# A change to a kernel

A Trainium2 kernel in raw Bass. Each change is traced through the code before it is run; then its result is given, and at the end why.

## The inputs

From the reference program:

~~~python
D_MODEL = 1024
BATCH = 1
SEQ = 256
DEPTH = 2
N_EVEN = (DEPTH + 1) // 2
N_ODD = DEPTH // 2
EPS = 1e-6
GLA_HEADS = 4
GLA_DK = 64
GLA_DV = 128
GLA_RANK = 16
GLA_TAU = 16.0
GLA_CHUNK = 64
GLA_QK = GLA_HEADS * GLA_DK
GLA_V = GLA_HEADS * GLA_DV
SWA_HEADS = 8
SWA_KV_HEADS = 2
SWA_HEAD_DIM = 64
SWA_GROUP = SWA_HEADS // SWA_KV_HEADS
WINDOW = 128
SWA_BLOCK = 128
SWA_Q = SWA_HEADS * SWA_HEAD_DIM
SWA_KV = SWA_KV_HEADS * SWA_HEAD_DIM
N_BUCKETS = 32
MAX_DISTANCE = 128
IN_SPLITS = (GLA_QK, GLA_QK, GLA_V, GLA_V, GLA_RANK, SWA_Q, SWA_KV, SWA_KV)
IN_COLS = GLA_QK + GLA_QK + GLA_V + GLA_V + GLA_RANK + SWA_Q + SWA_KV + SWA_KV
MIX_OUT = GLA_V + SWA_Q
POOL_WINDOWS = (2, 4, 8, 16)
POOL_GROUP = D_MODEL // 4
D_FF = 4 * D_MODEL
DEPTH_2 = 1
PLE_DIM = 256
MOBA_HEADS = 8
MOBA_HEAD_DIM = D_MODEL // 16
MOBA_WIDTH = MOBA_HEADS * MOBA_HEAD_DIM
MOBA_BLOCK = 256
MOBA_TOPK = 3
MOBA_Q_CHUNK = 64
RET_HEADS = 4
RET_HEAD_DIM = D_MODEL // 8
RET_CHUNK = 256
def setup_inputs(seed=0):
    out = dict(first_inputs(seed))
    for name, value in second_inputs(seed + 1).items():
        if name != "x":
            out[name + "_2"] = value
    return out
def setup_inputs(seed=0):
    import zlib
    import numpy as np
    out = dict(_drawn_inputs(seed))
    spreads = {}
    factors = {'gla_b_gate': 6.075,
     'gla_norm_w': 5.666,
     'attn_sinks': 8.0,
     'attn_norm_2': 3.161,
     'ret_norm_2': 7.448,
     'ffn_norm_2': 11.904,
     'conv_b_2': 31.371,
     'ple_norm_2': 200.0,
     'final_norm_2': 23.822,
     'p_2': 8.0,
     'w_ple_2': 8.0,
     'w_ple_gate_2': 8.0}
    for name, (base, spread) in spreads.items():
        noise = np.random.default_rng([zlib.crc32(name.encode()), seed]).standard_normal(out[name].shape)
        drawn = base * np.exp(spread * noise) if base else spread * noise
        out[name] = __import__('jax').numpy.asarray(drawn.astype(out[name].dtype))
    for name, factor in factors.items():
        out[name] = (out[name] * factor).astype(out[name].dtype)
    return out
~~~

## The kernel

This version passes the check below. Parts that the changes do not touch are left out, as marked.

~~~python
from contextlib import ExitStack
import concourse.bass as bass
from concourse import mybir
P = 128
F32 = mybir.dt.float32
F32R = mybir.dt.float32r
I32 = mybir.dt.int32
ALU = mybir.AluOpType
ACT = mybir.ActivationFunctionType
AX_X = mybir.AxisListType.X
S = 256
D = 1024
DT = D // P
COLS = 256
# ... lines 15 to 19 left out
EPS = 1e-6
GN_EPS = 1e-5
def first_block(t):
# ... lines 23 to 29 stand in the diff
    return max(e for e in range(f) if ADA_SLOT[e] == ADA_SLOT[f] and e not in ADA_EARLY) + 1
HEADS_GLA = 4
HEADS = 8
NEG = -1e30
HANKEL = 384
POOL_PAD = 16
N_ATTN, N_OUT = 0, 9
# ... lines 37 to 43 left out
C_ID, C_ANTI, C_HOT, C_MASK, C_DIST, C_DECAY, C_CNT = 0, 128, 256, 384, 512, 768, 1792
C_ALL = C_CNT + 4 * POOL_PAD
V_NORM, V_ADAB, V_FINAL, V_ATTN2, V_FFN2, V_PLE2, V_FINAL2 = 0, 32, 128, 136, 144, 152, 160
V_RET, V_PSCALE, V_CONVB, V_GLAW, V_BGATE, V_CONVW, V_C = 168, 172, 180, 202, 203, 205, 271
V_ALL = 279
# ... lines 49 to 53 left out
class Chain:
    def __init__(self, eng, sem):
        self.eng, self.sem, self.count, self.looped = eng, sem, 0, 0
    def __call__(self, ins):
        self.count += 1
        ins.then_inc(self.sem, 1)
        self.eng.wait_ge(self.sem, self.looped + self.count)
def build(nc, x, c, norm_w, ada_w, ada_b, attn_w_in, gla_w_gate, gla_b_gate, gla_norm_w, attn_sinks,
# ... lines 62 to 64 left out
    scratch = nc.dram_tensor("bias_rows", [HEADS, HANKEL], F32)
    def k_major(w):
        return w.rearrange("(t p) n -> p t n", p=P)
    w_in = k_major(attn_w_in[0])
# ... lines 69 to 79 left out
    ATTN_COLS = (2064, 1552, 0, 256, 1808, 512, 768, 1024, 1280)
    GLR_COL = 1536
    ctx = ExitStack()
    with ctx:
        def sb(name, shape, dt=F32, scope=ctx):
            return scope.enter_context(nc.sbuf_tensor(name, shape, dt))
        def sem(name):
            return ctx.enter_context(nc.semaphore(name))
# ... lines 88 to 96 left out
        X = sb("X", [P, DT, S])
        h_hi = sb("h_hi", [P, DT, S], F32R)
        h_lo = sb("h_lo", [P, DT, S], F32R)
        HN = [sb(f"HN{s}", [P, 2, S]) for s in range(2)]
# ... lines 101 to 103 left out
        rstd = sb("rstd", [P, S])
# ... lines 105 to 108 left out
        C = sb("C", [P, C_DECAY + 4 * POOL_PAD])
        V = sb("V", [P, V_ALL])
        c_silu = sb("c_silu", [P, DT])
        c_tmp = sb("c_tmp", [P, DT])
# ... lines 113 to 118 stand in the diff
        t_ln, t_rstd, t_ms, t_rstd7 = (sb(n, [P, 2]) for n in ("t_ln", "t_rstd", "t_ms", "t_rstd7"))
        tok_sq = sb("tok_sq", [P, 2, 4])
        with ExitStack() as att:
            MIX = sb("MIX", [P, DT, S], F32, att)
            BIAS = sb("BIAS", [P, HEADS, S], F32, att)
            Q4 = sb("Q4", [P, 4, S], F32, att)
            K4 = sb("K4", [P, 4, S], F32, att)
            V4 = sb("V4", [P, 2, 512], F32, att)
            SS = sb("SS", [P, 2, 2, S], F32, att)
            PR = sb("PR", [P, 2, 2, S], F32, att)
            PT = sb("PT", [P, 2, 4, P], F32, att)
            stat = sb("stat", [P, 2, 8], F32, att)
            sinks = sb("sinks", [P, HEADS], F32, att)
            wide = sb("wide", [P, 8, 512], F32, att)
            GV = sb("GV", [P, 2, 512], F32, att)
            GG = sb("GG", [P, 4, S], F32, att)
            GE = sb("GE", [P, 4, S], F32, att)
# ... lines 136 to 142 left out
            rb = sb("rb", [32, HEADS], F32, att)
# ... lines 144 to 160 left out
        p_rows, p_hi, p_lo, ple = HN[0], e_hi[:, 0:2, :], e_lo[:, 0:2, :], e_rest
        SG = HN
# ... lines 163 to 169 stand in the diff
            wide[:, n, :].rearrange("p (t s) -> p t s", t=2) for n in range(8))
        RQ, RK, RG, RT = (
# ... lines 172 to 177 stand in the diff
        ident, anti = C[:, C_ID:C_ID + P], C[:, C_ANTI:C_ANTI + P]
        chunk_mask = C[:, C_MASK:C_MASK + P].bitcast(I32)
        C_CNT_AT = C_DECAY
        KET = wide[:, 3, :].rearrange("p (a s) -> p a s", a=4)
        AM = wide[:, 6:8, :].rearrange("p k (h s) -> p k h s", h=4)
# ... lines 183 to 191 left out
        def halves(bank):
            return bank[:, :].rearrange("p (t s) -> p t s", t=2)
        def sems(*names):
            return [sem(n) for n in names]
        c_in, consts_in, vecs_in, x_in, small_in, glr_in, table_out, table_in, decay_in, p_in, out_done = sems(
            "c_in", "consts_in", "vecs_in", "x_in", "small_in", "glr_in", "table_out", "table_in", "decay_in",
# ... lines 198 to 204 stand in the diff
        a_free = sems(*(f"a_free{n}" for n in range(4)))
        down_half, down_free0, down_free1 = sems("down_half", "down_free0", "down_free1")
        dve_step, act_step, pe_step = sems("dve_step", "act_step", "pe_step")
# ... lines 208 to 213 stand in the diff
            "g_split", "g_ready", "max_ready", "prob_ready", "prob_scaled", "mix_ready")
        z_ready, decay_ready, exp_ready, gla_ready, osq_ready, ors_ready = sems(
            "z_ready", "decay_ready", "exp_ready", "gla_ready", "osq_ready", "ors_ready")
        vt_ready, am_clear, st_first, gate_sigmoid = sems("vt_ready", "am_clear", "st_first", "gate_sigmoid")
        uhi_ready, u_ready, pool_normed, pool_shifted, pool_squared = sems(
            "uhi_ready", "u_ready", "pool_normed", "pool_shifted", "pool_squared")
        conv_ready, gelu_ready, fhi_ready, f_ready = sems("conv_ready", "gelu_ready", "fhi_ready", "f_ready")
        e6_hi, e6_ready, x_ready = sems("e6_hi", "e6_ready", "x_ready")
        phi_ready, ple_done, token_ms, token_rstd, rows_dve, rows_act = sems(
            "phi_ready", "ple_done", "token_ms", "token_rstd", "rows_dve", "rows_act")
        fin2_in, gate_half, row_ready, row_squared = sems("fin2_in", "gate_half", "row_ready", "row_squared")
# ... lines 225 to 233 left out
            if v >= 2:
                take(f"att_out{r}{v - 2}", 3)
# ... lines 236 to 250 stand in the diff
                  ("scale2", 3), ("ms2", 2), ("shift2", 3), ("gate2", 0), ("scale3a", 3),
                  ("scale3b", 2), ("shift3a", 0), ("shift3b", 1), ("ms3", 3), ("gate3a", 2), ("gate3b", 3),
# ... lines 253 to 256 left out
        take_each(*((f"rs{h}", h % 2) for h in range(4)))
        take_each(("ro0", 2), ("ro1", 3), ("rm0", 0), ("rm1", 1), ("rv0", 2), ("rv1", 3), ("ms6", 2),
                  ("rows0", 2), ("rows1", 3), ("rows2", 2), ("ms7", 3), ("rows3", 2))
        def bank_empty(pe, name):
            bank, before = USE[name]
            if before:
                pe.wait_ge(a_free[bank], before)
            return A[bank]
        def bank_done(name, ins):
            ins.then_inc(a_full[USE[name][0]], 1)
        def bank_full(eng, name):
            bank, before = USE[name]
            eng.wait_ge(a_full[bank], before + 1)
            return A[bank]
        def bank_read(name, ins):
            ins.then_inc(a_free[USE[name][0]], 1)
        def bank_was_read(eng, name):
            bank, before = USE[name]
            eng.wait_ge(a_free[bank], before + 1)
        PARTS = ("shift", "scale", "gate")
# ... lines 277 to 282 left out
        def _(sp):
            def load(n, src, i=0):
                if n >= RAW:
                    sp.wait_ge(lo_done, n - RAW + 1 + i * 4)
                sp.dma_start(raw[n % RAW][:, 0:k_tiles(n), :], src).then_inc(raw_full[n % RAW], 16)
# ... lines 288 to 294 stand in the diff
                at = 0
                for vec in (final_norm_w, attn_norm_2, ffn_norm_2, ple_norm_2, final_norm_2, ret_norm_2,
# ... lines 297 to 299 left out
                    rows.append((r, r.shape[0], 1, at))
                    at += r.shape[0]
# ... lines 302 to 322 stand in the diff
                for layer in range(2):
                    with sp.Fori(0, 4) as i:
                        for j in range(4):
                            load(N_UP[layer] + j, w_up1[layer][:, :, bass.ds(i * 4 * COLS + j * COLS, COLS)], i)
                    with sp.Fori(0, 4) as i:
                        for j in range(4):
                            load(N_DOWN[layer] + j,
# ... lines 330 to 332 left out
                for j in range(14):
                    load(N_IN2 + j, w_in2[:, :, j * COLS:(j + 1) * COLS])
                    if j == 4:
                        sp.wait_ge(h_ready, 4 * SPLIT["n5"] + 1)
                        sp.dma_start(DECAY, shape_consts[:, C_DECAY:C_CNT].rearrange(
                            "p (h s) -> p h s", h=4)).then_inc(decay_in, 16)
                    if j == 5:
                        sp.wait_ge(h_ready, 4 * SPLIT["n5"] + 4)
                        sp.dma_start(p_rows[:, :, :], p_2[0, 0].rearrange("(k p) d -> p k d", p=P)
                                     ).then_inc(p_in, 16)
                sp.wait_ge(lo_done, N_PLE - RAW + 1)
                sp.dma_start(raw[N_PLE % RAW][:, :, :].rearrange("p (k g) n -> p k (g n)", k=2), w_ple
                             ).then_inc(raw_full[N_PLE % RAW], 16)
# ... lines 346 to 354 left out
                sp.wait_ge(e6_ready, 4)
# ... lines 356 to 363 left out
                for k, done in ((1, rows_dve), (0, rows_act)):
                    sp.wait_ge(done, 1)
                    sp.dma_start(out[0, k * P:(k + 1) * P, :], orow[:, k, :]).then_inc(out_done, 16)
                sp.wait_ge(out_done, 32)
        @block.gpsimd
        def _(pool):
            def load(f, m, k, part):
                pool.dma_start(ada_raw[ADA_SLOT[f]][:, :], ada[m][:, k, part * D:(part + 1) * D]).then_inc(
# ... lines 372 to 377 stand in the diff
                    continue
                if f >= 9:
                    pool.wait_ge(ada_used, ada_before(f))
                load(f, 0, k, part)
            for f in range(ADA_B, ADA_C):
                pool.wait_ge(ada_used, ada_before(f))
                load(f, 1, (f - ADA_B) // 2, (SCALE, SHIFT)[f % 2])
# ... lines 385 to 391 left out
            THIRDS = (((1, GATE), (2, SCALE), (2, SHIFT)), ((2, GATE), (3, SCALE), (3, SHIFT)))
            for q, (m, part) in enumerate(THIRDS[0]):
                pool.wait_ge(ada_used, ada_before(ADA_C + q))
# ... lines 395 to 398 left out
            with pool.Fori(1, DT) as i:
                for q, (m, part) in enumerate(THIRDS[0]):
                    pool.wait_ge(ada_used, i * 3 + (ADA_C + q - 2))
                    load_at(ADA_C + q, m, part, i)
            with pool.Fori(0, DT) as i:
                for q, (m, part) in enumerate(THIRDS[1]):
                    pool.wait_ge(ada_used, i * 3 + (ADA_D + q - 2))
# ... lines 406 to 408 left out
            with pool.Fori(0, DT) as i:
                pool.wait_ge(ada_used, i + ADA_E)
                load_at(ADA_E, 3, GATE, i)
        @block.tensor
        def _(pe):
# ... lines 414 to 493 left out
            def turn_sums(m, name, blocks):
                part = PARTS.index(name)
                for half in range(2):
                    dst = bank_empty(pe, f"{name}{m}{'ab'[half]}")
                    pe.wait_ge(ada_used, blocks)
                    for t in range(4):
                        at = (4 * half + t) * P
                        last = pe.transpose(dst[:, t * P:(t + 1) * P], sums_of(m, part)[:, part, at:at + P],
                                            ident)
                    bank_done(f"{name}{m}{'ab'[half]}", last)
            def add_sums(m, name, blocks):
                part = PARTS.index(name)
# ... lines 506 to 514 left out
            def scores(r, v):
# ... lines 516 to 518 left out
                for e in range(2):
                    kt = hp if r else int(hp // 2 != e)
                    half = slice(64 * e, 64 * e + 64)
# ... lines 522 to 534 left out
            def weighted(r, w):
# ... lines 536 to 538 left out
                for e in range(2):
                    col = (2 * hp + e) * 64 if r else hp // 2 * 64
# ... lines 541 to 553 left out
            bank_done("c", pe.transpose(bank_empty(pe, "c")[:, 0:DT], vrows[0:DT, 3, :], C[0:DT, C_ID:C_ID + DT]))
            def turn_x(q):
                dst = bank_empty(pe, f"x{q}")
                for t in range(2):
                    for k in range(2):
# ... lines 559 to 578 stand in the diff
                for m in range(2):
                    last = pe.matmul(dst[:, 0:S], ones[:, :], pool_squares[q][:, m, :],
                                     start=q == 0 and m == 0, stop=q == 3 and m == 1)
            bank_done("ms0", last)
            turn_sums(0, "scale", DT)
# ... lines 584 to 592 left out
            for t in range(DT):
                last = product(dst[0:16, 0:S], g_hi[:, t, :], g_lo[:, t, :], h_hi[:, t, :], h_lo[:, t, :],
                               t == 0, t == DT - 1)
            bank_done("glr", last)
            pe.wait_ge(vt_ready, 1)
            dst = bank_empty(pe, "vt")
            for k in range(2):
                last = pe.transpose(dst[:, k * P:k * P + P], VT[:, k * P:k * P + P], ident)
# ... lines 601 to 606 stand in the diff
                                 start=True, stop=True)
            bank_done("logits", last)
            pe.wait_ge(g_free[0], 1)
            pe.wait_ge(g_free[1], 1)
            scores(0, 0)
# ... lines 612 to 618 stand in the diff
            turned(0, 1)
            weighted(0, 0)
# ... lines 621 to 636 left out
            for k in range(2):
                dst = bank_empty(pe, f"gs{k}")
                for h in (0, 2, 1, 3):
                    half = slice(64 * (h % 2), 64 * (h % 2) + 64)
# ... lines 641 to 693 left out
            for m in range(2):
                bank_was_read(pe, f"go{m}")
                dst = bank_empty(pe, f"gm{m}")
# ... lines 697 to 702 stand in the diff
            for j in range(4):
                feature_block(N_OUT + j, 9 + j, split="mix0" if j == 0 else None,
                              order=(4, 5, 6, 7, 0, 1, 2, 3))
            def up(layer):
                with pe.Fori(0, 4) as i:
# ... lines 708 to 910 left out
        def _(dve):
            chain = Chain(dve, dve_step)
            ada_at = [0]
            def split_lo(n, i=0):
                k = k_tiles(n)
                dve.wait_ge(hi_done, n + 1 + i * 4)
                dve.tensor_tensor(w_lo[n % 2][:, 0:k, :], raw[n % RAW][:, 0:k, :],
                                  w_hi[n % 2][:, 0:k, :].bitcast(F32), ALU.subtract).then_inc(lo_done, 1)
            def ada_sum(f, m, k, part, i=0):
                if f in ADA_EARLY:
                    n = ADA_EARLY.index(f)
                    src = early[n]
                    dve.wait_ge(early_full[n], 16)
# ... lines 924 to 927 left out
                if m < 2 and k == 0 and part != GATE or f == 2 * DT:
                    dve.tensor_scalar(acc, src, c_silu[:, 0:1], None, ALU.mult).then_inc(ada_used, 1)
# ... lines 930 to 932 left out
                dve.wait_ge(ada_used, f - since + 1 + i * step)
                dve.scalar_tensor_tensor(out=acc, in0=src, scalar=c_silu[:, bass.ds(i * 2 + k, 1)], in1=acc,
                                         op0=ALU.mult, op1=ALU.add).then_inc(ada_used, 1)
            def ada_next(count):
                for f in range(ada_at[0], ada_at[0] + count):
                    if f < ADA_B:
                        part, k = first_block(f)
                        ada_sum(f, 0, k, part)
                    else:
                        ada_sum(f, 1, (f - ADA_B) // 2, (SCALE, SHIFT)[f % 2])
                ada_at[0] += count
            THIRDS = (((1, GATE), (2, SCALE), (2, SHIFT)), ((2, GATE), (3, SCALE), (3, SHIFT)))
            def ada_pair(layer, n, i):
                m, part = THIRDS[layer][n % 3]
                ada_sum((ADA_C, ADA_D)[layer] + n, m, n // 3, part, i)
            def part(m, name):
                at = PARTS.index(name) * DT
                b = V_ADAB + 3 * DT * m + at
                if f"{name}{m}" in USE:
                    src = bank_full(dve, f"{name}{m}")
                    ins = dve.tensor_tensor(MOD[:, m, at:at + DT], src[:, 0:DT], V[:, b:b + DT], ALU.add)
                    bank_read(f"{name}{m}", ins)
                    bank_was_read(dve, f"{name}{m}")
                    return None
                for half in "ab":
                    src = bank_full(dve, f"{name}{m}{half}")
                    t = 4 * "ab".index(half)
                    ins = dve.tensor_reduce(part_sums[:, t:t + 4],
                                            src[:, :].rearrange("p (t k) -> p t k", t=4), AX_X, ALU.add)
# ... lines 962 to 967 stand in the diff
            def modulation(m):
                chain(part(m, "scale"))
                factor(m)
                part(m, "shift").then_inc(mod_ready, 1)
                dve.wait_ge(mod_ready, m + (m < 2))
            ssq = [0]
            def add_squares(t, first):
# ... lines 975 to 981 left out
                dve.wait_ge(ssq_ready, ssq[0])
# ... lines 983 to 1002 left out
            def residual_tile(phase, n, g, m, gate, i=0):
# ... lines 1004 to 1010 left out
                if gate is None:
                    part = HN[0][:, m, :]
                    dve.tensor_tensor(part, A[m][:, 0:S], rstd[:, :], ALU.mult).then_inc(free, 1)
# ... lines 1014 to 1029 left out
            def low_pair(split, p, src, position=None, shift=None):
                position = p if position is None else position
                dve.wait_ge(hhi_ready, 4 * SPLIT[split] + position + 1)
                hi = h_hi[:, 2 * p:2 * p + 2, :].bitcast(F32)
                if shift is None:
                    ins = dve.tensor_tensor(h_lo[:, 2 * p:2 * p + 2, :], src, hi, ALU.subtract)
                else:
                    for m in range(2):
                        ins = dve.scalar_tensor_tensor(out=h_lo[:, 2 * p + m, :], in0=src[:, m, :],
                                                       scalar=shift[:, 2 * p + m:2 * p + m + 1],
                                                       in1=hi[:, m, :], op0=ALU.add, op1=ALU.subtract)
                ins.then_inc(h_ready, 1)
            def norm(split, k, gain, shift=None, roots=rstd, before_last=None):
                dve.wait_ge(rstd_ready, k + 1)
                for p in range(5):
                    if p < 4:
                        if p >= 2:
                            dve.wait_ge(h_ready, 4 * SPLIT[split] + p - 1)
                        if p == 3 and before_last:
                            before_last()
                        for m in range(2):
                            t = 2 * p + m
                            ins = dve.scalar_tensor_tensor(out=HN[p % 2][:, m, :], in0=X[:, t, :],
                                                           scalar=gain[:, t:t + 1], in1=roots[:, :],
                                                           op0=ALU.mult, op1=ALU.mult)
                        ins.then_inc(norm_ready, 1)
                    if p >= 1:
                        dve.wait_ge(norm_ready, 4 * NORMED[split] + p)
                        low_pair(split, p - 1, HN[(p - 1) % 2][:, :, :], shift=shift)
# ... lines 1059 to 1104 left out
            dve.memset(t8[:, :], NEG).then_inc(setup_ready, 1)
            dve.wait_ge(setup_ready, 1)
            chain(dve.memset(reset[:, :].rearrange("p (c j) -> p c j", j=64)[:, :, 0:1], 0.0))
            dve.wait_ge(c_sigmoid, 1)
            src = bank_full(dve, "c")
# ... lines 1110 to 1145 stand in the diff
                                           op1=ALU.subtract))
            chain(dve.tensor_scalar(GZ, GZ, 1.0 / 16.0, None, ALU.mult))
# ... lines 1148 to 1158 stand in the diff
            dve.wait_ge(g_free[3], 1)
            dve.tensor_tensor(GQ, GQ, EB, ALU.mult)
# ... lines 1161 to 1163 left out
            ada_next(2)
# ... lines 1165 to 1179 left out
            def increments(name, at, m, ch):
                src = bank_full(dve, name)
                for e in range(2):
                    half = slice(64 * e, 64 * e + 64)
# ... lines 1184 to 1219 left out
            def gated_out(m):
                mix = MIX[:, 2 * m:2 * m + 2, :]
                dve.tensor_tensor(mix, mix, GG[:, 2 * m:2 * m + 2, :], ALU.mult).then_inc(mix_ready, 1)
                dve.wait_ge(mix_ready, m + 1)
            gate_of(0)
# ... lines 1225 to 1230 stand in the diff
                low_pair("mix0", m, MIX[:, 2 * m:2 * m + 2, :], position=2 + m)
            split_lo(10)
            for j in range(4):
                residual_pair(N_OUT + j, 9 + j, 2 * j, MOD[:, 0, 2 * DT:], squares=j < 3)
                if j < 3:
                    split_lo(N_OUT + j + 2)
                    ada_next(1)
            ssq[0] += 1
            modulation(1)
            norm("n1", 1, GAIN[:, 1, :], MOD[:, 1, 0:DT])
            split_lo(N_OUT + 5)
# ... lines 1242 to 1307 left out
            for g in range(5):
                if g < 4:
# ... lines 1310 to 1321 left out
                    count = spread(C[:, C_CNT_AT + g * POOL_PAD:C_CNT_AT + (g + 1) * POOL_PAD], 2)
# ... lines 1323 to 1463 left out
            for g in range(4):
# ... lines 1465 to 1472 left out
                dve.wait_ge(hhi_ready, 4 * SPLIT["n7"] + g + 1)
# ... lines 1474 to 1479 left out
            for j in range(4):
                cols = slice(j * COLS, (j + 1) * COLS)
                for k in range(2):
                    gate = SG[j % 2][:, k, :]
# ... lines 1484 to 1494 left out
            dve.tensor_reduce(t_ms[:, :], tok_sq[:, :, :], AX_X, ALU.add).then_inc(token_ms, 1)
# ... lines 1496 to 1499 left out
        def _(act):
            chain = Chain(act, act_step)
            def split_hi(n, i=0):
                k = k_tiles(n)
                act.wait_ge(raw_full[n % RAW], 16 * (n // RAW + 1) + i * 16)
                if n >= 2:
                    act.wait_ge(block_used, n - 1 + i * 4)
                act.activation(w_hi[n % 2][:, 0:k, :], raw[n % RAW][:, 0:k, :], ACT.Copy
                               ).then_inc(hi_done, 1)
            def root(norm):
                src = bank_full(act, f"ms{norm}")
                bank_read(f"ms{norm}", act.activation(ln_ms[:, :], src[:, 0:S], ACT.Ln, bias=eps6[:, 0:1],
# ... lines 1512 to 1517 stand in the diff
                        split_hi(before_last)
                    act.wait_ge(norm_ready, 4 * NORMED[split] + p + 1)
                    src = HN[p % 2]
                    if shift is None:
                        ins = act.activation(h_hi[:, 2 * p:2 * p + 2, :], src[:, :, :], ACT.Copy)
                    else:
                        for m in range(2):
                            t = 2 * p + m
                            ins = act.activation(h_hi[:, t, :], src[:, m, :], ACT.Identity,
                                                 bias=shift[:, t:t + 1])
                    ins.then_inc(hhi_ready, 1)
            def high_mix(p):
                act.activation(h_hi[:, 2 * p:2 * p + 2, :], MIX[:, 2 * p:2 * p + 2, :], ACT.Copy
                               ).then_inc(hhi_ready, 1)
            def leave(n, u, dst, scale=1.0):
                act.wait_ge(block_used, n + 1)
                act.activation(dst, halves(G[u % 4]), ACT.Copy, scale=scale).then_inc(g_free[u % 4], 1)
# ... lines 1535 to 1544 left out
            def probs(r, v):
                hp, keys = v // 2, S if v % 2 else P
                act.wait_ge(max_ready, ATT_UNITS * r + v + 1)
                for e in range(2):
# ... lines 1549 to 1552 left out
                    ins = act.activation(PR[:, v % 2, e, 0:keys], SS[:, v % 2, e, 0:keys], ACT.Exp,
                                         bias=nm, accum_out=stat[:, v % 2, 4 + e:5 + e])
# ... lines 1555 to 1564 left out
            def head_roots(names, eps, roots):
                for m, name in enumerate(names):
                    src = bank_full(act, name)
                    bank_read(name, act.activation(roots[m], halves(src), ACT.Ln, bias=eps[:, 0:1],
                                                   scale=1.0 / P))
                for m, name in enumerate(names):
                    bank_was_read(act, name)
                    act.activation(roots[m], roots[m], ACT.Exp, scale=-0.5).then_inc(ors_ready, 1)
            src = bank_full(act, "c")
            act.activation(c_tmp[:, :], src[:, 0:DT], ACT.Sigmoid).then_inc(c_sigmoid, 1)
            act.preload_act_table_set(ROOTS)
            for q in range(4):
# ... lines 1577 to 1591 stand in the diff
            act.activation(K4[:, 0, :], G[0][:, 0:S], ACT.Copy)
            act.activation(K4[64:128, 1, :], G[0][0:64, 0:S], ACT.Copy)
            act.activation(K4[0:64, 1, :], G[0][64:128, 0:S], ACT.Copy).then_inc(g_free[0], 1)
            split_hi(2)
            src = bank_full(act, "glr")
            bank_read("glr", act.activation(GL[:, :], src[0:16, 0:S], ACT.Copy))
# ... lines 1598 to 1604 left out
            for m in range(2):
                act.activation(GZ[:, m, :], halves(src)[:, m, :], ACT.Identity,
                               bias=V[:, V_BGATE + m:V_BGATE + m + 1])
            for m in range(2):
                ins = act.activation(GA[:, m, :], halves(src)[:, m, :], ACT.Abs,
                                     bias=V[:, V_BGATE + m:V_BGATE + m + 1])
# ... lines 1611 to 1613 left out
            act.activation(GA, GA, ACT.Ln, bias=one[:, 0:1]).then_inc(z_ready, 1)
# ... lines 1615 to 1621 left out
            for m in range(2):
                for ch in range(4):
                    toks = slice(ch * 64, ch * 64 + 64)
                    ins = act.activation(KE[:, m, toks], GB[:, m, toks], ACT.Exp, scale=-1.0,
                                         bias=GB[:, m, ch * 64 + 63:ch * 64 + 64])
# ... lines 1627 to 1649 left out
            for m in range(2):
                src = bank_full(act, f"ds{m}")
                for e in range(2):
                    half = slice(64 * e, 64 * e + 64)
# ... lines 1654 to 1672 left out
            act.activation(GE[:, 0:2, :], GG[:, 0:2, :], ACT.Sigmoid).then_inc(gate_sigmoid, 1)
            prob_turned(0, 7)
            act.wait_ge(block_used, 9)
            act.activation(GE[:, 2:4, :], halves(G[0]), ACT.Sigmoid).then_inc(gate_sigmoid, 1)
            bank_was_read(act, "att_out03")
# ... lines 1678 to 1680 left out
            bank_was_read(act, "att_out07")
            high_mix(3)
            for m in range(2):
                act.wait_ge(mix_ready, m + 1)
                high_mix(m)
            split_hi(10)
            act.preload_act_table_set(ROOTS)
            for j in range(3):
                split_hi(N_OUT + j + 2)
            act.wait_ge(g_free[0], 4)
            act.wait_ge(ssq_ready, SQUARES[1] - 1)
            act.activation(sq[:, :, :], X[:, 6:8, :], ACT.Square).then_inc(ssq_ready, 1)
            split_hi(N_OUT + 5)
            root(1)
            act.wait_ge(mod_ready, 2)
            high_norm("n1", MOD[:, 1, 0:DT])
            def mlp(layer):
                start = chain.count
                with act.Fori(0, 4) as i:
                    chain.looped = i * 4
                    for j in range(4):
# ... lines 1702 to 1709 left out
                        act.activation(u_hi[:, bass.ds(i * 8 + 2 * j, 2), :], relu[j % 2][:, :, :],
                                       ACT.Copy).then_inc(uhi_ready, 1)
                chain.looped, chain.count = 0, start + 16
                with act.Fori(0, 4) as i:
                    for j in range(4):
                        if layer and j == 3:
                            for m in range(2):
                                act.wait_ge((down_free0, down_free1)[m], i + 7)
                                at = bass.ds(i * 2 + m, 1)
                                act.activation(e_hi[:, at, :].rearrange("p a s -> p (a s)"),
                                               X[:, at, :].rearrange("p a s -> p (a s)"), ACT.Identity,
                                               scale=gain5[:, at]).then_inc(e5_hi, 1)
# ... lines 1722 to 1725 left out
            for g in range(4):
                act.wait_ge(pool_normed, g + 1)
                for t in (2 * g, 2 * g + 1):
                    ins = act.activation(pad[0][:, t, POOL_PAD:], pad[0][:, t, POOL_PAD:], ACT.Identity,
                                         bias=MOD[:, 2, t:t + 1])
                ins.then_inc(pool_shifted, 1)
            for g in range(4):
                act.wait_ge(norm_ready, 4 * NORMED["pool"] + g + 1)
# ... lines 1734 to 1844 left out
            def gate(j, k):
# ... lines 1846 to 1852 left out
                act.activation(SG[j % 2][:, k, :], G[u % 4][:, 0:COLS], ACT.Sigmoid,
                               scale=t_rstd7[:, k:k + 1]).then_inc(g_free[u % 4], 1)
            def square(j, k):
                act.wait_ge(row_ready, 2 * j + k + 1)
                act.activation(sq[:, k, :], x_tok[:, k, j * COLS:(j + 1) * COLS], ACT.Square,
                               accum_out=tok_sq[:, k, j:j + 1]).then_inc(row_squared, 1)
# ... lines 1859 to 1925 left out
~~~

## The check

Each version is built for the chip and then run in the instruction-level simulator with its race detector on. The run must end, and the outputs must be finite and agree with the reference within bounds. A version can fail by a data race, a semaphore race, a deadlock, NaN or inf, wrong values, a read of memory that it has not written, or a refusal by the build. The simulator fills memory that was never written with NaN and refuses most reads of bytes that still belong to an earlier tile.

## Change 1, to the kernel above

~~~diff
--- before.py
+++ after.py
@@ -23,7 +23,7 @@
     return (1, 0, 2)[t // DT], t % DT
 SHIFT, SCALE, GATE = 0, 1, 2
 ADA_B, ADA_C, ADA_D, ADA_E = 24, 40, 64, 88
-ADA_EARLY = (3, 4, 5, 6, 7, 8, 19, 20)
+ADA_EARLY = (*range(3, 16), 19, 20)
 ADA_SLOT = [1 if f >= ADA_E else f % 3 for f in range(96)]
 ADA_LOADS = [sum(ADA_SLOT[e] == ADA_SLOT[f] and e not in ADA_EARLY for e in range(f + 1)) for f in range(96)]
 def ada_before(f):
@@ -113,6 +113,7 @@
         MOD = sb("MOD", [P, 4, 3 * DT])
         GAIN = sb("GAIN", [P, 4, DT])
         part_sums = sb("part_sums", [P, DT])
+        mod_sums = sb("mod_sums", [P, 3 * DT])
         gate_ps = sb("gate_ps", [P, DT])
         final_sq = sb("final_sq", [P, DT])
         gain5 = sb("gain5", [P, DT])
@@ -163,7 +164,12 @@
         pool_squares = (sq_sum, sq, *HN)
         ln_ms5, rstd5 = sq[:, 0, :], sq[:, 1, :]
         early = [raw[1 + n // 2][:, 4 * (n % 2):4 * (n % 2) + 4, :].rearrange("p k n -> p (k n)")
-                 for n in range(6)] + [b[:, :, :].rearrange("p t s -> p (t s)") for b in (GE, GG)]
+                 for n in range(5)]
+        early += [b[:, :, :].rearrange("p t s -> p (t s)") for b in (Q4, K4, V4, GV)] + [
+            PT[:, :, :, :].rearrange("p a b s -> p (a b s)"),
+            wide[:, 4:6, :].rearrange("p a b -> p (a b)"), wide[:, 6:8, :].rearrange("p a b -> p (a b)"),
+            SS[:, :, :, :].rearrange("p a b s -> p (a b s)")]
+        early += [b[:, :, :].rearrange("p t s -> p (t s)") for b in (GE, GG)]
         def sums_of(m, part):
             return late_acc if m == 3 or (m, part) == (2, GATE) else ada_acc
         GQ, GK, GZ, GA, GB, EB, ENB, KE = (
@@ -172,6 +178,7 @@
             wide[:, 2 * n:2 * n + 2, :].rearrange("p a b -> p (a b)").rearrange("p (t s) -> p t s", t=4)
             for n in range(4))
         x_rows = wide[:, 0:4, :].rearrange("p (k a) b -> p k (a b)", k=2)
+        HN0 = wide[:, 0:4, :].rearrange("p a (t s) -> p (a t) s", t=2)
         hankel = MIX
         t8 = SS[0:HEADS, :, :, :].rearrange("p a b s -> p (a b s)")[:, 0:HANKEL]
         vrows = PR[:, 0, :, :].rearrange("p a s -> p (a s)").rearrange("p (n s) -> p n s", n=4)
@@ -198,7 +205,8 @@
             "p_in", "out_done")
         raw_full = sems(*(f"raw_full{n}" for n in range(RAW)))
         ada_full = sems(*(f"ada_full{n}" for n in range(3)))
-        early_full = sems(*(f"early_full{n}" for n in range(8)))
+        early_full = sems(*(f"early_full{n}" for n in range(len(ADA_EARLY))))
+        rb_in = sem("rb_in")
         hi_done, lo_done, block_used, ada_used = sems("hi_done", "lo_done", "block_used", "ada_used")
         g_free = sems(*(f"g_free{n}" for n in range(4)))
         a_full = sems(*(f"a_full{n}" for n in range(4)))
@@ -208,6 +216,7 @@
         norm_ready, hhi_ready, h_ready, ssq_ready, rstd_ready, ms5_scaled = sems(
             "norm_ready", "hhi_ready", "h_ready", "ssq_ready", "rstd_ready", "ms5_scaled")
         e5_hi, e5_ready = sems("e5_hi", "e5_ready")
+        shift_ready = sem("shift_ready")
         pool_done = sem("pool_done")
         acc_clear, mod_ready, setup_ready, c_sigmoid = sems("acc_clear", "mod_ready", "setup_ready", "c_sigmoid")
         g_split, g_ready, max_ready, prob_ready, prob_scaled, mix_ready = sems(
@@ -236,15 +245,15 @@
         def take_each(*names):
             for name, bank in names:
                 take(name, bank)
-        take_each(("c", 1), ("vecs", 0), ("table", 1), ("x0", 2), ("x1", 3), ("x2", 0), ("x3", 1),
-                  ("ms0", 2), ("scale0a", 3), ("scale0b", 0), ("flip0", 1), ("flip1", 2), ("flip2", 3), ("flip3", 0),
-                  ("shift0a", 1), ("shift0b", 2))
+        take_each(("c", 1), ("table", 0), ("vecs", 3), ("x0", 2), ("x1", 1), ("x2", 0), ("x3", 3),
+                  ("ms0", 2), ("scale0a", 1), ("scale0b", 0), ("flip0", 3), ("flip1", 2), ("flip2", 1), ("flip3", 0),
+                  ("shift0a", 3), ("shift0b", 2))
         S0, T0, V0 = ([f"{name}0{v}" for v in range(ATT_UNITS)] for name in ("scores", "turned", "att_out"))
         for bank, names in (
                 (0, (S0[0], S0[2], S0[4], S0[6], "go0", "gm0")),
                 (1, (S0[1], S0[3], "gs0", S0[5], S0[7], "gm1")),
-                (2, ("glr", "gate0a", *T0[0:3], "kend", *T0[3:5], "ds0", T0[5], "go1", *T0[6:8])),
-                (3, ("vt", "logits", "gate0b", *V0[0:2], "gs1", *V0[2:4], "ds1", "ds2", *V0[4:8]))):
+                (2, ("glr", *T0[0:3], "kend", *T0[3:5], "ds0", T0[5], "go1", T0[6], "gate0a", T0[7])),
+                (3, ("vt", "logits", *V0[0:2], "gs1", *V0[2:4], "ds1", "ds2", *V0[4:6], "gate0b", *V0[6:8]))):
             for name in names:
                 take(name, bank)
         take_each(("scale1a", 3), ("scale1b", 0), ("shift1a", 1), ("shift1b", 3), ("ms1", 2), ("gate1", 3),
@@ -288,7 +297,7 @@
             with nc.allow_non_contiguous_dma(reason="weight blocks"):
                 sp.dma_start(C[:, 0:C_DECAY], shape_consts[:, 0:C_DECAY]).then_inc(consts_in, 16)
                 sp.dma_start(vrows[0:DT, 3, :], c[0].rearrange("(t p) -> t p", p=P)).then_inc(c_in, 16)
-                sp.dma_start(x_rows, x[0].rearrange("(k p) d -> p k d", p=P)).then_inc(x_in, 16)
+                sp.dma_start(rb[:, :], rel_bias).then_inc(rb_in, 16)
                 sp.dma_start(C[:, C_DECAY:], shape_consts[:, C_CNT:C_ALL]).then_inc(small_in, 16)
                 rows = [(norm_w.rearrange("l s (t p) -> (l s t) p", p=P), 32, 0, 0),
                         (ada_b.rearrange("l s (t p) -> (l s t) p", p=P), 96, 0, 32)]
@@ -302,21 +311,21 @@
                 rows.append((conv_w_2[0].rearrange("j (t p) -> (j t) p", p=P), 3 * F2T, 2, 0))
                 for r, count, slot, at in rows:
                     sp.dma_start(vrows[at:at + count, slot, :], r).then_inc(vecs_in, 16)
-                sp.dma_start(rb[:, :], rel_bias).then_inc(small_in, 16)
+                sp.dma_start(x_rows, x[0].rearrange("(k p) d -> p k d", p=P)).then_inc(x_in, 16)
+                bank_was_read(sp, "table")
+                sp.dma_start(scratch.ap(), t8[:, :]).then_inc(table_out, 16)
                 sp.dma_start(w_gla[:, :], gla_w_gate[0]).then_inc(small_in, 16)
                 sp.dma_start(sinks[:, :], bass.AP(attn_sinks.tensor, attn_sinks.offset, [[0, P], [1, HEADS]])
                              ).then_inc(small_in, 16)
                 sp.dma_start(g_raw[:, :, :], w_in[:, :, GLR_COL:GLR_COL + 16]).then_inc(glr_in, 16)
-                bank_was_read(sp, "table")
-                sp.dma_start(scratch.ap(), t8[:, :]).then_inc(table_out, 16)
-                load(N_ATTN, w_in[:, :, ATTN_COLS[0]:ATTN_COLS[0] + COLS])
                 sp.wait_ge(table_out, 16)
-                sp.wait_ge(ada_used, 10)
                 sp.dma_start(hankel[:, :, :],
                              bass.AP(scratch, 0, [[1, P], [HANKEL, HEADS], [1, S]])).then_inc(table_in, 16)
+                load(N_ATTN, w_in[:, :, ATTN_COLS[0]:ATTN_COLS[0] + COLS])
+                sp.wait_ge(early_full[ADA_EARLY.index(2 * DT - 2)], 16)
                 for j, col in enumerate(ATTN_COLS[1:], 1):
                     if j < RAW:
-                        sp.wait_ge(ada_used, (14, 16, 16)[j - 1])
+                        sp.wait_ge(ada_used, (5, 7, 8)[j - 1])
                     load(N_ATTN + j, w_in[:, :, col:col + COLS])
                 for j in range(4):
                     load(N_OUT + j, w_out1[:, :, j * COLS:(j + 1) * COLS])
@@ -372,6 +381,10 @@
                     ada_full[ADA_SLOT[f]], 16)
             for f in range(3 * DT):
                 part, k = first_block(f)
+                if f == 2 * DT - 1:
+                    pool.wait_ge(table_out, 16)
+                if f == 2 * DT:
+                    pool.wait_ge(raw_full[1], 16)
                 if f in ADA_EARLY:
                     n = ADA_EARLY.index(f)
                     pool.dma_start(early[n], ada[0][:, k, part * D:(part + 1) * D]).then_inc(early_full[n], 16)
@@ -559,20 +572,18 @@
                         last = pe.transpose(dst[:, t * S + k * P:t * S + k * P + P],
                                             x_rows[:, k, (2 * q + t) * P:(2 * q + t + 1) * P], ident)
                 bank_done(f"x{q}", last)
-            pe.wait_ge(x_in, 16)
-            turn_x(0)
-            turn_x(1)
+            pe.wait_ge(rb_in, 16)
+            bank_done("table", pe.matmul(bank_empty(pe, "table")[0:HEADS, 0:P], rb[:, :],
+                                         C[0:32, C_HOT:C_HOT + P], start=True, stop=True))
             pe.wait_ge(vecs_in, 16 * 13)
             dst = bank_empty(pe, "vecs")
             for slot, count, at in ((0, P, 0), (1, 77, 128), (2, 3 * F2T, V_CONVW)):
                 last = pe.transpose(dst[:, at:at + count], vrows[0:count, slot, :],
                                     C[0:count, C_ID:C_ID + count])
             bank_done("vecs", last)
-            pe.wait_ge(small_in, 64)
-            bank_done("table", pe.matmul(bank_empty(pe, "table")[0:HEADS, 0:P], rb[:, :],
-                                         C[0:32, C_HOT:C_HOT + P], start=True, stop=True))
-            turn_x(2)
-            turn_x(3)
+            pe.wait_ge(x_in, 16)
+            for q in range(4):
+                turn_x(q)
             dst = bank_empty(pe, "ms0")
             for q in range(4):
                 pe.wait_ge(ssq_ready, q + 1)
@@ -601,6 +612,7 @@
             bank_done("vt", last)
             feature_block(1, 1)
             bank_was_read(pe, "glr")
+            pe.wait_ge(small_in, 48)
             dst = bank_empty(pe, "logits")
             for m in range(2):
                 last = pe.matmul(dst[:, m * S:m * S + S], w_gla[:, m * P:m * P + P], GL[:, :],
@@ -612,7 +624,6 @@
             first_half(2)
             scores(0, 1)
             second_half(2)
-            turn_sums(0, "gate", ADA_B)
             scores(0, 2)
             first_half(3)
             turned(0, 0)
@@ -697,6 +708,7 @@
                 bank_done(f"gm{m}", pe.matmul(halves(dst), ones[:, :], OSQ[:, 2 * m:2 * m + 2, :],
                                               start=True, stop=True))
             second_half(8)
+            turn_sums(0, "gate", ADA_B)
             turned(0, 7)
             weighted(0, 6)
             weighted(0, 7)
@@ -962,6 +974,10 @@
                     bank_read(f"{name}{m}{half}", ins)
                     bank_was_read(dve, f"{name}{m}{half}")
                 return dve.tensor_tensor(MOD[:, m, at:at + DT], part_sums[:, :], V[:, b:b + DT], ALU.add)
+            def with_bias(first, count, col):
+                return dve.tensor_tensor(MOD[:, :, :].rearrange("p m n -> p (m n)")[:, first:first + count],
+                                         mod_sums[:, col:col + count], V[:, V_ADAB + first:V_ADAB + first + count],
+                                         ALU.add)
             def factor(m):
                 return dve.scalar_tensor_tensor(out=GAIN[:, m, :], in0=MOD[:, m, DT:2 * DT], scalar=1.0,
                                                 in1=V[:, DT * m:DT * (m + 1)], op0=ALU.add, op1=ALU.mult)
@@ -1110,36 +1126,58 @@
             ins = dve.tensor_tensor(c_silu[:, :], c_tmp[:, :], src[:, 0:DT], ALU.mult)
             bank_read("c", ins)
             bank_was_read(dve, "c")
+            src = bank_full(dve, "table")
+            bank_read("table", dve.tensor_copy(t8[:, P:2 * P], src[0:HEADS, 0:P]))
             ada_next(5)
             src = bank_full(dve, "vecs")
             bank_read("vecs", dve.tensor_copy(V[:, 0:V_C], src[:, 0:V_C]))
-            src = bank_full(dve, "table")
-            bank_read("table", dve.tensor_copy(t8[:, P:2 * P], src[0:HEADS, 0:P]))
             bank_was_read(dve, "vecs")
             dve.tensor_tensor(final_sq[:, :], V[:, V_FINAL:V_FINAL + DT], V[:, V_FINAL:V_FINAL + DT], ALU.mult)
             dve.tensor_tensor(gain5[:, :], V[:, V_FINAL:V_FINAL + DT], V[:, V_ATTN2:V_ATTN2 + DT], ALU.mult)
-            ada_next(7)
+            ada_next(6)
+            for half in "ab":
+                bank_was_read(dve, f"scale0{half}")
+            chain(with_bias(DT, DT, DT))
+            chain(factor(0))
+            ssq[0] = 4
+            dve.wait_ge(rstd_ready, 1)
+            for p in range(4):
+                for t in (2 * p, 2 * p + 1):
+                    ins = dve.scalar_tensor_tensor(out=HN0[:, t, :], in0=X[:, t, :], scalar=GAIN[:, 0, t:t + 1],
+                                                   in1=rstd[:, :], op0=ALU.mult, op1=ALU.mult)
+                ins.then_inc(norm_ready, 1)
+                ada_next(1)
+            split_lo(0)
             dve.wait_ge(g_split, 1)
             dve.tensor_tensor(g_lo[:, :, :], g_raw[:, :, :], g_hi[:, :, :].bitcast(F32), ALU.subtract
                               ).then_inc(g_ready, 1)
-            chain(part(0, "scale"))
-            factor(0)
-            split_lo(0)
-            ada_next(4)
-            part(0, "shift").then_inc(mod_ready, 1)
+            ada_next(1)
+            src = bank_full(dve, "shift0b")
+            ins = dve.tensor_reduce(part_sums[:, 4:8], src[:, :].rearrange("p (t k) -> p t k", t=4), AX_X, ALU.add)
+            bank_read("shift0b", ins)
+            bank_was_read(dve, "shift0a")
+            dve.tensor_tensor(MOD[:, 0, 0:4], mod_sums[:, 0:4], V[:, V_ADAB:V_ADAB + 4], ALU.add
+                              ).then_inc(mod_ready, 1)
+            bank_was_read(dve, "shift0b")
+            dve.tensor_tensor(MOD[:, 0, 4:8], part_sums[:, 4:8], V[:, V_ADAB + 4:V_ADAB + 8], ALU.add
+                              ).then_inc(shift_ready, 1)
             dve.wait_ge(mod_ready, 1)
-            ssq[0] = 4
-            norm("n0", 0, GAIN[:, 0, :], MOD[:, 0, 0:DT])
+            for p in range(4):
+                if p == 2:
+                    dve.wait_ge(shift_ready, 1)
+                dve.wait_ge(norm_ready, p + 1)
+                low_pair("n0", p, HN0[:, 2 * p:2 * p + 2, :], shift=MOD[:, 0, 0:DT])
             split_lo(1)
             ada_next(3)
             split_lo(2)
-            ada_next(5)
+            ada_next(2)
             for q in range(4):
                 bank_was_read(dve, f"flip{q}")
-            dve.wait_ge(small_in, 64)
+            dve.wait_ge(small_in, 48)
             biased(0, 0)
             split_lo(3)
             scaled(0, 0)
+            ada_next(1)
             biased(0, 1)
             dve.wait_ge(z_ready, 1)
             chain(dve.scalar_tensor_tensor(out=GZ, in0=GZ, scalar=0.0, in1=GA, op0=ALU.min,
@@ -1148,11 +1186,10 @@
             dve.tensor_tensor_scan(wide[:, 4, :], reset[:, :], wide[:, 2, :], 0.0, ALU.mult, ALU.add
                                    ).then_inc(decay_ready, 1)
             scaled(0, 1)
-            chain(part(0, "gate"))
             biased(0, 2)
             split_lo(4)
             scaled(0, 2)
-            ada_next(1)
+            ada_next(3)
             biased(0, 3)
             split_lo(5)
             dve.wait_ge(exp_ready, 1)
@@ -1225,6 +1262,9 @@
             gated_out(0)
             low_pair("mix0", 2, MIX[:, 4:6, :], position=0)
             gate_of(1)
+            for half in "ab":
+                bank_was_read(dve, f"gate0{half}")
+            with_bias(2 * DT, DT, 0)
             low_pair("mix0", 3, MIX[:, 6:8, :], position=1)
             gated_out(1)
             for m in range(2):
@@ -1512,6 +1552,12 @@
                                                       scale=1.0 / D))
                 bank_was_read(act, f"ms{norm}")
                 act.activation(rstd[:, :], ln_ms[:, :], ACT.Exp, scale=-0.5).then_inc(rstd_ready, 1)
+            def rows_along(bank, col):
+                for t in range(4):
+                    tile = bank[:, t * P:(t + 1) * P]
+                    ins = act.activation(tile, tile, ACT.Copy,
+                                         accum_out=mod_sums[:, col + t:col + t + 1])
+                return ins
             def high_norm(split, shift=None, before_last=None):
                 for p in range(4):
                     if p == 3 and before_last is not None:
@@ -1577,15 +1623,25 @@
                 src = bank_full(act, f"x{q}")
                 act.activation(pool_squares[q][:, :, :], halves(src), ACT.Square).then_inc(ssq_ready, 1)
                 bank_read(f"x{q}", act.activation(X[:, 2 * q:2 * q + 2, :], halves(src), ACT.Copy))
+            root(0)
+            for half in range(2):
+                src = bank_full(act, f"scale0{'ab'[half]}")
+                bank_read(f"scale0{'ab'[half]}", rows_along(src, DT + 4 * half))
             act.wait_ge(glr_in, 16)
             act.activation(g_hi[:, :, :], g_raw[:, :, :], ACT.Copy).then_inc(g_split, 1)
-            split_hi(0)
-            root(0)
             for q in range(4):
                 src = bank_full(act, f"flip{q}")
                 bank_read(f"flip{q}", act.activation(BIAS[:, 2 * q:2 * q + 2, :], halves(src), ACT.Copy))
+            split_hi(0)
+            src = bank_full(act, "shift0a")
+            bank_read("shift0a", rows_along(src, 0))
             act.wait_ge(mod_ready, 1)
-            high_norm("n0", MOD[:, 0, 0:DT])
+            for p in range(4):
+                if p == 2:
+                    act.wait_ge(shift_ready, 1)
+                for t in (2 * p, 2 * p + 1):
+                    ins = act.activation(h_hi[:, t, :], HN0[:, t, :], ACT.Identity, bias=MOD[:, 0, t:t + 1])
+                ins.then_inc(hhi_ready, 1)
             split_hi(1)
             act.wait_ge(block_used, 1)
             act.activation(VT, G[0][:, S:2 * S], ACT.Copy).then_inc(vt_ready, 1)
~~~

### Trace

1. The diff in order.
 - `ADA_EARLY` grows from 8 to 15 blocks: 3..15, 19 and 20.
 - New SBUF tile `mod_sums` [P, 24].
 - `early` is rebuilt over raw[1..3], Q4, K4, V4, GV, PT, wide[4:6], wide[6:8], SS, GE, GG.
 - New view `HN0` over wide[0:4], shared with `x_rows`.
 - `early_full` resized; new semaphores `rb_in` and `shift_ready`.
 - Banks reassigned for the set-up names; `gate0a` moves late in bank 2 (between T0[6] and T0[7]) and `gate0b` late in bank 3 (between V0[5] and V0[6]).
 - SP order: rel_bias early, x later, new waits on `early_full` and `ada_used` (5, 7, 8).
 - Pool: waits at f == 15 (`table_out`) and f == 16 (`raw_full[1]`).
 - PE: table first, then vecs, then x; `small_in` 48 before logits; `turn_sums(0, "gate", ADA_B)` moves behind `second_half(8)`.
 - DVE: new `with_bias`; the n0 norm is inlined over HN0; `chain(part(0, "gate"))` is removed; near the end of attention `gate0a`/`gate0b` are waited for and `with_bias(2 * DT, DT, 0)` follows.
 - ACT: new `rows_along`, used for scale0a, scale0b and shift0a; inlined n0 high part.

2. Early buffers. The indices are f=3..7 -> raw (n=0..4), f=8 Q4, 9 K4, 10 V4, 11 GV, 12 PT, 13 wide[4:6], 14 wide[6:8], 15 SS, 19 GE, 20 GG: 5+4+1+2+1+2 = 15, matching the tuple. Does SP overwrite raw too soon? raw[1] holds f=3,4, used when `ada_used` is 5; raw[2] holds 5,6, used at 7; raw[3] holds 7, used at 8. The waits `(5, 7, 8)[j - 1]` match.

3. Is SS (f=15) loaded over `t8` while t8 is being sent? Pool does `pool.wait_ge(table_out, 16)` at f == 2 * DT - 1 = 15, and `table_out` belongs to the DMA that reads t8. Sixteen is the full DMA increment, which the Trainium skill's DMA page takes as completion. Closed.

4. Does f=16's wait make a ring? `raw_full[1]` rises from SP's load j=1, which needs `early_full[ADA_EARLY.index(14)]` (already issued by Pool) and `ada_used` 5. DVE reaches 5 in its first `ada_next(5)`, on blocks 0..4, none behind that wait. No ring.

5. Small inputs. `small_in` now counts C[:, C_DECAY:], w_gla and sinks: 3 x 16 = 48, as both new waits ask. `rb` has its own `rb_in`, and the table matmul waits for it.

6. HN0 against x_rows. DVE writes HN0 after `rstd_ready` 1. That follows `root(0)`, which needs ms0, which PE issues after all four `turn_x`. The transposes complete in order, so the reads of x_rows are over. GZ on wide[2] is written by ACT after logits, hence after glr's matmuls, which consume h_lo from the low_pair readers of HN0. Ordered.

7. Scale and shift path. `rows_along(src, DT + 4 * half)` fills mod_sums 8..15, and its last instruction carries the `bank_read`. DVE waits `bank_was_read` for both halves, then reads mod_sums[:, 8:16]. shift0a fills 0..3 and DVE reads 0..3 after its `bank_was_read`; shift0b is reduced by DVE itself into part_sums[4:8]. The in-place ACT tile is fp32 in PSUM, a legal write. `mod_ready` rises once here and `modulation(1)` wants 2, unchanged. Each of these banks has exactly one `bank_read`.

8. DVE's block count. 5 + 6 + 4x1 + 1 = 16 by shift; then 3 + 2 + 1 + 3 = 25. Before: 5 + 7 + 4 + 3 + 5 + 1 = 25. Block 24 (f=ADA_B) comes after the gate blocks 16..23, so the gate's `ada_used` >= 24 is met.

9. Gate path. PE now runs
 `second_half(8)`, `turn_sums(0, "gate", ADA_B)`, `turned(0, 7)`.
 `turn_sums` fills `gate0a` in bank 2 and `gate0b` in bank 3, with `bank_done` raising `a_full[2]` and `a_full[3]`. Who reads them and raises `a_free`? The old reader was `part(0, "gate")`, whose loop does `bank_full`, `tensor_reduce` and `bank_read` for each half. The diff deletes that call. The new DVE code is only
 `for half in "ab": bank_was_read(dve, f"gate0{half}")` and `with_bias(2 * DT, DT, 0)`.
 That is a wait with no increment of its own, expecting ACT to have put sums into mod_sums[:, 0:8].

10. Does ACT do so somewhere unprinted? `rows_along` is new in this diff, so no unchanged line can call it. The printed calls are scale0a, scale0b and shift0a. Hunk offsets: 1225 -> 1262 is +37, then +3 gives 40 and 1512 -> 1552 is +40; +6 gives 46 and 1577 -> 1623 is +46. No hunk hides between them and none follows the n0 hunk. The ACT lines where gates are handled (`gate_sigmoid`, `prob_turned(0, 7)`, `bank_was_read(act, "att_out03")`) are untouched. An unchanged left-out reader is also excluded: in the passing version the one `bank_read` per half came from `part`, and a second would have put the a_free counts off.

11. Consequence, with counts. Let gate0a be use number b of bank 2, so `before` = b. T0[7] is the next use, with `before` = b + 1. PE's `turned(0, 7)` takes its bank by `bank_empty`, which waits `a_free[2]` >= b + 1. All earlier uses give at most b, since gate0a's read never comes. PE stops there. In bank 3, V0[6] likewise needs gate0b's read. DVE stops at the latest at `bank_was_read(dve, "gate0a")`, which wants the same b + 1. ACT's `prob_turned(0, 7)` waits for PE's turned scores, so it cannot raise `a_free[2]` either. Later uses of bank 2 come only after PE passes that point.

12. Could another fault come first? Moving the gate sums keeps ada_acc's GATE part live longer, but ADA_B blocks write only SCALE and SHIFT. The accumulator clear lies in left-out lines and is not judged. No printed line shows an unordered access before the stop.

13. Weighing. The missing reader of gate0a and gate0b blocks PE and DVE on every schedule, before any output is written. Forecast: the build or the simulator finds instructions waiting for ever on `a_free[2]`.

Verdict before the run: it deadlocks (chance of passing: 3 in 100).

### Result

The version deadlocked.

~~~text
DeadlockException: Deadlock detected!
simulate(): machine quiescent with 23 timeline(s) still parked — deadlock:
  core 0 I-1297: parked on SemWait { wait: SyncWait { sync_type: semaphore, id: 148, ant_name: Some("a_free2"), wait_mode: sem_ge_imm, wait_value: Some(16), wait_reg: None }, receive_overhead_ns: 29 }
  core 0 I-462: parked on SemWait { wait: SyncWait { sync_type: semaphore, id: 137, ant_name: Some("ada_used"), wait_mode: sem_ge_imm, wait_value: Some(38), wait_reg: None }, receive_overhead_ns: 8 }
  core 0 I-5213: parked on SemWait { wait: SyncWait { sync_type: semaphore, id: 157, ant_name: Some("hhi_ready"), wait_mode: sem_ge_imm, wait_value: Some(5), wait_reg: None }, receive_overhead_ns: 7 }
  core 0 I-6815: parked on SemWait { wait: SyncWait { sync_type: semaphore, id: 144, ant_name: Some("a_full2"), wait_mode: sem_ge_imm, wait_value: Some(17), wait_reg: None }, receive_overhead_ns: 8 }
[cut]
~~~

## Trying a fix

Steps 9 to 11 found it. The message's `a_free2` >= 16 is PE at `turned(0, 7)`, since `gate0a` is use 15 of bank 2; `a_full2` >= 17 is ACT at `prob_turned(0, 7)`; `hhi_ready` >= 5 is DVE's first mix0 `low_pair`. The list is cut.

~~~diff
--- before.py
+++ after.py
@@ -1728,4 +1728,7 @@
             act.wait_ge(g_free[3], 2)
             act.activation(GE[:, 0:2, :], GG[:, 0:2, :], ACT.Sigmoid).then_inc(gate_sigmoid, 1)
+            for half in range(2):
+                src = bank_full(act, f"gate0{'ab'[half]}")
+                bank_read(f"gate0{'ab'[half]}", rows_along(src, 4 * half))
             prob_turned(0, 7)
             act.wait_ge(block_used, 9)
~~~

ACT supplies both missing reads and fills `mod_sums` 0..7. PE stands past `turn_sums`, so both gate banks fill without `prob_turned(0, 7)`; reading them before it makes no ring. The columns reused from shift0a were read before `mod_ready` 1, which ACT has awaited. No space is added. The main risk is the left-out clearing of ada_acc's GATE part, which might now run before PE's later transposes, or another hidden fault. Chance of passing: 88 in 100.

The patched version passed the check.

The pass confirms that two ACT reads ahead of `prob_turned(0, 7)` let both banks go on, and that no hidden fault fails this check; the patched version was not run on a chip. It cures the fault: each gate half is summed and released once. Nothing of the change is given up, but ACT's copy for T0[7] now stands behind both gate halves. The forecast's doubt about clearing ada_acc concerned left-out lines; the pass shows no race there.

## Why change 1 failed

The deciding rule comes from the code: a bank's next user waits for the previous reader's increment, and `bank_was_read` adds none. Before the change, the loop in `part(0, "gate")` gave one `bank_read` for each half. A chip would hang too; the Trainium skill's page on debugging hangs names unsatisfiable semaphore waits as a cause.

The trace in hindsight. Steps 9 to 11 decided it, and they hold. Step 11 relied on `prob_turned`, whose body is left out; the message supports its claim that ACT waits there. Step 9 named `mod_sums[:, 0:8]` as what `with_bias(2 * DT, DT, 0)` reads, but the trace did not remark that, with no gate reader, columns 4 to 7 had no printed writer and columns 0 to 3 held only the sums of shift0a. The stop hid that second consequence; in the patched version the two `rows_along` calls write all eight columns before DVE's waits pass.

To carry over. When a change moves the evacuation of a PSUM bank from one engine to another, find for each use the one line that releases it, and check that this line does not stand behind anything that waits, directly or through another engine, for the bank's next use.
